# A change to a kernel

A Trainium2 kernel in Tile for eight cores. Each change is traced through the code before it is run; then its result is given, and at the end why.

## The inputs

From the reference program:

~~~python
D_MODEL = 2048
BATCH = 1
SEQ = 256
DEPTH = 1
HEAD_DIM = 128
A_HEADS = 4
A_WIDTH = A_HEADS * HEAD_DIM
A_BLOCK = 256
A_TOPK = 3
A_QCHUNK = 32
RPE_BUCKETS = 32
RPE_MAX_DIST = 128
B_HEADS = 4
B_DK = 128
B_DV = 256
B_KWIDTH = B_HEADS * B_DK
B_VWIDTH = B_HEADS * B_DV
B_LOWRANK = 16
B_GATE_NORM = 16.0
B_CHUNK = 64
C_GROUPS = 4
C_GROUP_DIM = 128
C_WIDTH = C_GROUPS * C_GROUP_DIM
C_CHUNK = 128
N_BRANCH = 3
D_FF = 4 * D_MODEL
EPS = 1e-6
NEG_INF = -1e30
IN_WIDTHS = (A_WIDTH, A_WIDTH, A_WIDTH, B_KWIDTH, B_KWIDTH, B_VWIDTH, B_VWIDTH, B_LOWRANK, C_WIDTH, C_WIDTH, D_MODEL, D_MODEL, D_MODEL)
IN_WIDTH = sum(IN_WIDTHS)
kernel_name = "hybrid_moba_gla_gmlp_block"
_first_inputs = setup_float32
_narrow_inputs = setup_float32
~~~

The reference program's inputs, by name, type and shape, before any split over the cores:

~~~text
x: bfloat16 [1, 256, 2048]
rpe_table: bfloat16 [32, 4]
norm1_g: bfloat16 [1, 2048]
w_in: bfloat16 [1, 2048, 11792]
q_norm_g: bfloat16 [1, 128]
k_norm_g: bfloat16 [1, 128]
gla_lr_w: bfloat16 [1, 16, 512]
gla_lr_b: bfloat16 [1, 512]
gla_out_g: bfloat16 [1, 256]
sg_ln_g: bfloat16 [1, 512]
sg_ln_b: bfloat16 [1, 512]
sg_w: bfloat16 [1, 4, 128, 128]
sg_b: bfloat16 [1, 4, 128]
w_br_a: bfloat16 [1, 512, 2048]
w_br_b: bfloat16 [1, 1024, 2048]
w_br_c: bfloat16 [1, 512, 2048]
w_o: bfloat16 [1, 2048, 2048]
norm2_g: bfloat16 [1, 2048]
w_ff1: bfloat16 [1, 2048, 8192]
w_ff2: bfloat16 [1, 8192, 2048]
~~~

## The kernel

This version passes the check below. Parts that the changes do not touch are left out, as marked.

~~~python
import contextlib
import math
import numpy as np
import concourse.bass as bass
from concourse import mybir
BF = mybir.dt.bfloat16
F32 = mybir.dt.float32
ACT = mybir.ActivationFunctionType
OP = mybir.AluOpType
AX = mybir.AxisListType
EPS = 1e-6
NEG = -1e30
GROUP = [list(range(8))]
C8 = ("core_a", "core_b", "hbm")
def input_shard_spec():
    return {
        "w_br_a": (None, None, C8),
        "w_br_b": (None, None, C8),
        "w_br_c": (None, None, C8),
        "w_o": (None, None, C8),
        "norm2_g": (None, C8),
        "w_ff1": (None, None, C8),
    }
# ... lines 24 to 36 left out
def kernel(tc, ins, outs):
    nc = tc.nc
    out = outs[0][0]
    w_in = ins["w_in"][0].rearrange("(k p) c -> p k c", p=128)
    c_basis = nc.inline_tensor(_bias_basis(), name="c_basis")
    scr = nc.dram_tensor("bias_scr", [2, 128, 512], BF)
    DEP = mybir.DependencyInfo(mybir.DependencyClass.Sync, mybir.DependencyReason.DATA)
    chain = []
    holds = []
    def load(dst, src, depth=4):
        d = nc.sync.dma_start(out=dst, in_=src)
        for w in holds:
            tc.add_manual_dep(d.ins, w, DEP, reason="load behind exchange")
        holds.clear()
        if len(chain) >= depth:
            tc.add_manual_dep(d.ins, chain[-depth], DEP, reason="bounded loads in flight")
        chain.append(d.ins.name)
    with contextlib.ExitStack() as st:
        st.enter_context(tc.manual_schedule(engines={mybir.EngineType.SP, mybir.EngineType.PE, mybir.EngineType.Activation, mybir.EngineType.DVE}))
        K = st.enter_context(tc.sbuf_pool(name="keep", bufs=1))
        PG = st.enter_context(tc.psum_pool(name="pg", bufs=2))
        PT = st.enter_context(tc.psum_pool(name="pt", bufs=2))
        PM = st.enter_context(tc.psum_pool(name="pm", bufs=4))
        def mmt(w=512):
            return PM.tile([128, 512], F32, name="mm")
        def gt_():
            return PG.tile([128, 512], F32, name="gg")
        def trt():
            return PT.tile([128, 8, 128], BF, name="tr")
        wbr = K.tile([128, 16, 256], BF, name="wbr")
        wo = K.tile([128, 16, 256], BF, name="wo")
        w1 = K.tile([128, 16, 1024], BF, name="w1")
        w2 = K.tile([128, 4, 2048], BF, name="w2")
        w2c = K.tile([128, 8, 4, 256], BF, name="w2c")
        gth = K.tile([128, 6, 256], BF, name="gth")
        ypay = K.tile([128, 512], BF, name="ypay")
        yall = K.tile([128, 8, 512], BF, name="yall")
        mpay = K.tile([128, 512], BF, name="mpay")
        mx_ = [K.tile([128, 2080], BF, name=f"mall{j}") for j in range(2)]
        mall = [m[:, 0:2048].rearrange("p (r c) -> p r c", r=8) for m in mx_]
        rr = [mx_[0][:].rearrange("p (r c) -> p r c", r=8), mall[1]]
        hpay = K.tile([128, 512], BF, name="hpay")
        hall = [K.tile([128, 8, 256], BF, name=f"hall{j}") for j in range(2)]
        aall = [w[:].rearrange("p (r a) b -> p r (a b)", r=8) for w in (wbr, wo)]
        fall = [yall[:, 4 * t:4 * t + 4, :].rearrange("p a (b c) -> p (a b) c", b=2) for t in range(2)]
        xo = K.tile([128, 2, 256], BF, name="xo")
        xoT = K.tile([128, 2, 256], F32, name="xoT")
        g2 = K.tile([128, 2], F32, name="g2")
        g2h = K.tile([128, 2], F32, name="g2h")
        hrow = K.tile([128, 2, 256], F32, name="hrow")
        ssq = K.tile([128, 2], F32, name="ssq")
        w1v = ins["w_ff1"][0].rearrange("(k p) c -> p k c", p=128)
        w2v = ins["w_ff2"][0].rearrange("(r m p) c -> p r m c", p=128, m=8)
        def load_w1(q):
            for b in range(4):
                load(w1[:, 4 * b:4 * b + 4, q * 256:(q + 1) * 256], w1v[:, 4 * b:4 * b + 4, q * 256:(q + 1) * 256])
        def load_w2r(m):
            for b in range(2):
                load(w2[:, m, b * 1024:(b + 1) * 1024], w2v[:, bass.ds(pid, 1), 4 + m, b * 1024:(b + 1) * 1024].rearrange("p r c -> p (r c)"), 3)
        def load_w2c(r):
            load(w2c[:, r], w2v[:, r, 0:4, bass.ds(pid * 256, 256)], 3)
        ident = K.tile([128, 128], BF, name="ident")
        g2b = K.tile([128, 2], BF, name="g2b")
        uT = K.tile([128, 256], F32, name="uT")
        identf = K.tile([128, 128], F32, name="identf")
        g1r = K.tile([16, 128], BF, name="g1r")
        tab4 = K.tile([33, 4], BF, name="tab4")
        basis = w1[0:33, 8, 0:512]
        x = w1[:, 0:4, :].rearrange("p (t a) b -> p t (a b)", t=2)
        xv = ins["x"][0].rearrange("(t p) d -> p t d", p=128)
        for c in range(4):
            load(x[:, :, c * 512:(c + 1) * 512], xv[:, :, c * 512:(c + 1) * 512])
            if c == 0:
                nc.sync.dma_start(out=g1r[:], in_=ins["norm1_g"][0, :].rearrange("(k p) -> k p", p=128))
        nc.scalar.dma_start(out=tab4[0:32, :], in_=ins["rpe_table"][:, :])
        warm = w2[:, 0, 0:512]
        nc.vector.memset(warm, 0.0)
        pid = nc.partition_id()
        mhalf = K.tile([128, 2], F32, name="mhalf")
        nc.vector.memset(mhalf[:], -0.5)
        def rsq(ap):
            nc.gpsimd.tensor_tensor(out=ap, in0=ap, in1=mhalf[:, 0:ap.shape[1]], op=OP.pow)
        ones = K.tile([128, 128], F32, name="ones")
        nc.gpsimd.memset(ones[:], 1.0)
        nc.gpsimd.affine_select(out=identf[:], in_=ones[:], pattern=[[-1, 128]], compare_op=OP.is_equal, fill=0.0, base=0, channel_multiplier=1)
        nc.vector.tensor_copy(ident[:], identf[:])
        nc.gpsimd.dma_start(out=basis, in_=c_basis[:, :])
        nc.vector.memset(tab4[32:33, :], 1.0)
        with tc.collective(replica_groups=GROUP, shared_outs=[yall[:], wbr[:], wo[:]] + [m[:] for m in mx_] + [m[:] for m in hall], sems=11) as cc:
            def post(tag, gate_full, gate_half):
                for b in range(4):
                    load(wo[:, 4 * b:4 * b + 4], ins["w_o"][0].rearrange("(k p) c -> p k c", p=128)[:, 4 * b:4 * b + 4])
                def ya(i, t):
                    return yall[:, 1 + 4 * (i // 2), (i % 2) * 256 + t * 128:(i % 2) * 256 + t * 128 + 128]
                def yb_(i, t):
                    return yall[:, 2 * (i // 2), (i % 2) * 256 + t * 128:(i % 2) * 256 + t * 128 + 128]
                def yc(g, t):
                    return yall[:, 3 + 4 * t, g * 128:(g + 1) * 128]
                with tc.sbuf_pool(name="mid" + tag, bufs=1, reuse_waits="tile") as M:
                    def merge(t):
                        acc = None
                        for gi, src, base, n in ((0, ya, 0, 4), (2, yc, 12, 4), (1, yb_, 4, 8)):
                            ps = mmt()
                            for j in range(2):
                                for k in range(n):
                                    nc.tensor.matmul(ps[:, j * 128:(j + 1) * 128], lhsT=wbr[:, base + k, j * 128:(j + 1) * 128], rhs=src(k, t), start=(k == 0), stop=(k == n - 1))
                            m = M.tile([128, 256], F32, name=f"m{gi}", bufs=2)
                            nc.vector.scalar_tensor_tensor(out=m[:], in0=gth[:, gi * 2 + t, :], scalar=1.0, in1=ps[:, 0:256], op0=OP.add, op1=OP.mult)
                            if acc is not None:
                                dst = mpay[:, t * 256:(t + 1) * 256] if gi == 1 else m[:]
                                last = nc.vector.tensor_tensor(out=dst, in0=acc[:], in1=m[:], op=OP.add)
                            acc = m
                        inc = cc.remote_dma_broadcast_einops(mall[t], mpay[:, t * 256:(t + 1) * 256], remote_sem=cc.sems[1 + t], repeat="R p f -> S p R f")
                        cc.wait_inc(cc.sems[1 + t], inc, acquire=[mall[t]])
                        return last
                    def project(t):
                        ps = mmt()
                        for j in range(2):
                            for k in range(16):
                                nc.tensor.matmul(ps[:, j * 128:(j + 1) * 128], lhsT=wo[:, k, j * 128:(j + 1) * 128], rhs=mall[t][:, k // 2, (k % 2) * 128:(k % 2) * 128 + 128], start=(k == 0), stop=(k == 15))
                        if t == 1:
                            nc.scalar.activation(out=uT[:], in_=ps[:, 0:256], func=ACT.Copy, scale=0.5)
                        for j in range(2):
                            last = nc.vector.scalar_tensor_tensor(out=hpay[:, t * 256 + j * 128:t * 256 + (j + 1) * 128], in0=ps[:, j * 128:(j + 1) * 128], scalar=g2h[:, j:j + 1], in1=xoT[:, j, t * 128:(t + 1) * 128], op0=OP.mult, op1=OP.add)
                        inc = cc.remote_dma_broadcast_einops(hall[t][:], hpay[:, t * 256:(t + 1) * 256], remote_sem=cc.sems[3 + t], repeat="R p f -> S p R f")
                        cc.wait_inc(cc.sems[3 + t], inc, acquire=[hall[t][:]])
                        return last
                    def rows(t):
                        ps = mmt()
                        for k in range(16):
                            nc.tensor.matmul(ps[:, 0:256], lhsT=mall[t][:, k // 2, (k % 2) * 128:(k % 2) * 128 + 128], rhs=wo[:, k, :], start=(k == 0), stop=(k == 15))
                        nc.vector.scalar_tensor_tensor(out=hrow[:, t, :], in0=ps[:, 0:256], scalar=0.5, in1=xo[:, t, :], op0=OP.mult, op1=OP.add)
                        hj = M.tile([128, 256], F32, name="hj")
                        nc.scalar.activation(out=hj[:], in_=hrow[:, t, :], func=ACT.Square, accum_out=ssq[:, t:t + 1])
                    gate_full(2, 1)
                    gate_half(1, 0)
                    m0 = merge(0)
                    gate_half(1, 1)
                    nc.vector.tensor_copy(g2[:], g2b[:])
                    nc.vector.tensor_scalar(out=g2h[:], in0=g2[:], scalar1=0.5, scalar2=None, op0=OP.mult)
                    pt = trt()
                    for i in range(2):
                        for j in range(2):
                            nc.tensor.transpose(pt[:, j * 2 + i, :], xo[:, i, j * 128:(j + 1) * 128], ident[:])
                    for j in range(2):
                        nc.vector.tensor_scalar(out=xoT[:, j, :], in0=pt[:, j * 2:j * 2 + 2, :].rearrange("p a b -> p (a b)"), scalar1=g2[:, j:j + 1], scalar2=None, op0=OP.mult)
                    merge(1)
                    load_w1(0)
                    holds.append(m0.ins.name)
                    load_w1(1)
                    h0 = project(0)
                    rows(0)
                    h1 = project(1)
                    holds.append(h0.ins.name)
                    load_w1(2)
                    holds.append(h1.ins.name)
                    load_w1(3)
                with tc.sbuf_pool(name="late" + tag, bufs=1, reuse_waits="tile") as L:
                    act = L.tile([128, 4, 256], BF, name="act")
                    apay = [L.tile([128, 512], BF, name=f"ap{t}") for t in range(2)]
                    pp = [L.tile([128, 8, 260 if t == 0 else 256], BF, name=f"pp{t}") for t in range(2)]
                    fpay = L.tile([128, 2, 256], BF, name="fpay")
                    tot = L.tile([128, 2], F32, name="tot")
                    st4 = L.tile([128, 4], BF, name="st4")
                    def stats():
                        ps = gt_()
                        for j in range(2):
                            nc.tensor.transpose(ps[:, j * 128:(j + 1) * 128], uT[:, j * 128:(j + 1) * 128], identf[:])
                        nc.vector.tensor_tensor(out=hrow[:, 1, :], in0=ps[:, 0:256], in1=xo[:, 1, :], op=OP.add)
                        hj = L.tile([128, 256], F32, name="hj")
                        nc.scalar.activation(out=hj[:], in_=hrow[:, 1, :], func=ACT.Square, accum_out=ssq[:, 1:2])
                        nc.vector.tensor_copy(st4[:, 0:2], ssq[:])
                        nc.vector.tensor_tensor(out=st4[:, 2:4], in0=ssq[:], in1=st4[:, 0:2], op=OP.subtract)
                        nc.vector.tensor_copy(pp[0][:, :, 256:260], st4[:].rearrange("p (o c) -> p o c", o=1).to_broadcast([128, 8, 4]))
                    def ffn1(hh, t):
                        for b in range(2):
# ... lines 213 to 217 left out
                            rl = L.tile([128, 2, 128], F32, name="rl", bufs=2)
# ... lines 219 to 224 left out
                        if hh == 0:
                            inc = cc.remote_dma_broadcast_einops(aall[t], apay[t][:], remote_sem=cc.sems[5 + t], repeat="R p f -> S p R f")
                            cc.wait_inc(cc.sems[5 + t], inc, acquire=[aall[t]])
                    for m in range(4):
                        load_w2r(m)
# ... lines 230 to 236 left out
                    red = [L.tile([128, 256], F32, name=f"red{t}") for t in range(2)]
                    for t in range(2):
# ... lines 239 to 249 left out
                        inc = cc.remote_dma_broadcast_einops(rr[t], pp[t][:], remote_sem=cc.sems[7 + t], rearrange="R p S f -> S p R f")
                        cc.wait_inc(cc.sems[7 + t], inc, acquire=[rr[t]])
                    tot4 = L.tile([128, 4], F32, name="tot4")
                    nc.vector.tensor_reduce(out=tot4[:], in_=rr[0][:, :, 256:260].rearrange("p r t -> p t r"), axis=AX.X, op=OP.add)
# ... lines 254 to 257 left out
                    for t in range(2):
# ... lines 259 to 265 left out
                        inc = cc.remote_dma_broadcast_einops(fall[t], fpay[:, t, :], remote_sem=cc.sems[9 + t], repeat="R p f -> S p R f")
                        cc.wait_inc(cc.sems[9 + t], inc, acquire=[fall[t]])
                        nc.sync.dma_start(out=ov[t], in_=fall[t])
            with tc.sbuf_pool(name="early", bufs=1) as E:
                xT = E.tile([128, 16, 256], BF, name="xT")
                wbuf = E.tile([128, 16, 1024], BF, name="wbuf")
                wg = E.tile([128, 3, 16, 256], BF, name="wg")
                rstd = E.tile([128, 2], F32, name="rstd")
                rbc = E.tile([128, 256], F32, name="rbc")
                ss4 = E.tile([128, 2, 2], F32, name="ss4")
                rb = E.tile([128, 2, 128], F32, name="rb")
                g1T = E.tile([128, 16], F32, name="g1T")
                def front(heat):
# ... lines 279 to 284 left out
                    def sq(h, i):
                        nc.scalar.activation(out=w2[:, 3, 1024:2048], in_=x[:, i, h * 1024:(h + 1) * 1024], func=ACT.Square, accum_out=ss4[:, i, h:h + 1])
                    for c in range(8):
                        if c % 2 == 0:
                            ps = trt()[:, 0:4, :]
                        else:
                            ps = PG.tile([128, 8, 128], BF, name="gg")[:, 0:4, :]
                        for kk in range(2):
                            for i in range(2):
                                nc.tensor.transpose(ps[:, kk * 2 + i, :], x[:, i, (2 * c + kk) * 128:(2 * c + kk + 1) * 128], ident[:])
                        for _ in range(1):
                            nc.tensor.matmul(wps[:, 0:128], lhsT=warm[:, 0:128], rhs=warm[:, 0:128], start=True, stop=True)
                        if c in (3, 6):
                            for kk in range(2):
                                nc.scalar.activation(out=xT[:, 2 * c + kk, :], in_=ps[:, 2 * kk:2 * kk + 2, :].rearrange("p a b -> p (a b)"), func=ACT.Copy, scale=g1T[:, 2 * c + kk:2 * c + kk + 1])
                        else:
                            nc.vector.tensor_tensor(out=xT[:, 2 * c:2 * c + 2, :], in0=ps.rearrange("p (k i) t -> p k (i t)", i=2), in1=g1T[:, 2 * c:2 * c + 2].rearrange("p (k o) -> p k o", o=1).to_broadcast([128, 2, 256]), op=OP.mult)
                        if c in (0, 4):
                            sq(0, c // 4)
                    sq(1, 0)
                    sq(1, 1)
                def finish_rstd():
                    nc.vector.tensor_tensor(out=rstd[:], in0=ss4[:, :, 0], in1=ss4[:, :, 1], op=OP.add)
                    nc.vector.tensor_scalar(out=rstd[:], in0=rstd[:], scalar1=1.0 / 2048, scalar2=EPS, op0=OP.mult, op1=OP.add)
                    rsq(rstd[:])
                    nc.vector.tensor_copy(rb[:], rstd[:].rearrange("p (i o) -> p i o", o=1).to_broadcast([128, 2, 128]))
                def rbc_mm():
                    psr = mmt()
                    for i in range(2):
                        nc.tensor.matmul(psr[:, i * 128:(i + 1) * 128], lhsT=rb[:, i, :], rhs=identf[:], start=True, stop=True)
                    return psr
                def rbc_ev(psr):
                    nc.vector.tensor_copy(rbc[:], psr[:, 0:256])
                def make_rbc():
                    rbc_ev(rbc_mm())
                def load_gates():
                    for gi in (0, 2, 1):
                        off = 5648 + 2048 * gi
                        for b in range(4):
                            load(wg[:, gi, 4 * b:4 * b + 4], w_in[:, 4 * b:4 * b + 4, bass.ds(pid * 256 + off, 256)], 4 if gi == 0 else 3)
                    load_wbr()
                    nc.sync.dma_start(out=xo[:], in_=xv[:, :, bass.ds(pid * 256, 256)])
                    nc.sync.dma_start(out=g2b[:], in_=ins["norm2_g"][0, :].rearrange("(j p) -> p j", p=128))
                def gate_mm(ps, gi, j):
                    for k in range(16):
                        nc.tensor.matmul(ps[:, 0:256], lhsT=wg[:, gi, k, j * 128:(j + 1) * 128], rhs=xT[:, k, :], start=(k == 0), stop=(k == 15))
                        yield
                def gate_ev(ps, gi, j):
                    gl = E.tile([128, 256], F32, name="gl", bufs=2)
                    nc.vector.tensor_tensor(out=gl[:], in0=ps[:, 0:256], in1=rbc[:], op=OP.mult)
                    nc.scalar.activation(out=gth[:, gi * 2:gi * 2 + 2, j * 128:(j + 1) * 128], in_=gl[:].rearrange("p (t c) -> p t c", t=2), func=ACT.Tanh, scale=0.5)
                def gate_full(gi, j):
                    ps = gt_()
                    for _ in gate_mm(ps, gi, j):
                        pass
                    gate_ev(ps, gi, j)
                def gate_half(gi, t):
                    ps = gt_()
                    ts = slice(t * 128, (t + 1) * 128)
                    for j in range(2):
                        for k in range(16):
                            nc.tensor.matmul(ps[:, j * 128:(j + 1) * 128], lhsT=wg[:, gi, k, j * 128:(j + 1) * 128], rhs=xT[:, k, ts], start=(k == 0), stop=(k == 15))
                    gl = E.tile([128, 256], F32, name="gl", bufs=2)
                    nc.vector.tensor_tensor(out=gl[:].rearrange("p (j t) -> p j t", j=2), in0=ps[:, 0:256].rearrange("p (j t) -> p j t", j=2), in1=rbc[:, ts].rearrange("p (o t) -> p o t", o=1).to_broadcast([128, 2, 128]), op=OP.mult)
                    nc.scalar.activation(out=gth[:, gi * 2 + t, :], in_=gl[:], func=ACT.Tanh, scale=0.5)
                def gate_seq():
                    seq = ((0, 0), (0, 1), (2, 0))
                    pg = [gt_() for _ in range(2)]
                    for n in range(2):
                        yield from gate_mm(pg[n], *seq[n])
                    for n in range(2):
                        gate_ev(pg[n], *seq[n])
                    pg.append(mmt())
                    yield from gate_mm(pg[2], *seq[2])
                    gate_ev(pg[2], *seq[2])
                def send_y():
                    inc = cc.remote_dma_broadcast_einops(yall[:], ypay[:], remote_sem=cc.sems[0], repeat="R p f -> S p R f")
                    cc.wait_inc(cc.sems[0], inc, acquire=[yall[:]])
                fill = []
                def pump(n=10 ** 6):
                    for _ in range(n):
                        if next(fill[0], 1) == 1:
                            break
                def start_gates():
                    fill[:] = [gate_seq()]
                def load_wbr():
                    for n, base, cnt in (("w_br_a", 0, 4), ("w_br_c", 12, 4), ("w_br_b", 4, 8)):
                        for b in range(cnt // 4):
                            load(wbr[:, base + 4 * b:base + 4 * b + 4], ins[n][0].rearrange("(k p) c -> p k c", p=128)[:, 4 * b:4 * b + 4])
                def arm_b(A):
# ... lines 375 to 378 left out
                    lrw = A.tile([16, 128], BF, name="lrw")
                    lrb16 = A.tile([128, 1], BF, name="lrb16")
                    ong = A.tile([128, 256], BF, name="ong")
# ... lines 382 to 394 left out
                    gm = A.tile([128, 2, 64], F32, name="gm")
                    nc.gpsimd.affine_select(out=gm[:].rearrange("p a b -> p (a b)"), in_=ones[:], pattern=[[1, 128]], compare_op=OP.is_ge, fill=0.0, base=0, channel_multiplier=-1)
                    nc.gpsimd.affine_select(out=gm[:, 1, :], in_=gm[:, 1, :], pattern=[[0, 64]], compare_op=OP.is_ge, fill=0.0, base=-64, channel_multiplier=1)
                    gmi = A.tile([128, 128], mybir.dt.uint32, name="gmi")
                    nc.gpsimd.tensor_copy(gmi[:], gm[:].rearrange("p a b -> p (a b)"))
                    rmask = A.tile([128, 4, 64], F32, name="rmask")
                    nc.gpsimd.memset(rmask[:], 1.0)
                    nc.gpsimd.memset(rmask[:, :, 0:1], 0.0)
                    qz = A.tile([128, 3, 128], BF, name="qz")
                    nc.gpsimd.memset(qz[:], 0.0)
                    a_sb = A.tile([128, 2, 128], BF, name="a_sb")
                    nc.gpsimd.memset(a_sb[:], 0.0)
                    lrb = A.tile([128, 1], F32, name="lrb")
                    hr = A.tile([128, 2], F32, name="hr")
# ... lines 409 to 412 left out
                    lrs = A.tile([128, 2, 16], BF, name="lrs")
                    v = A.tile([128, 2, 256], BF, name="v")
# ... lines 415 to 417 left out
                    def k_mm(k0, k1):
                        for k in range(k0, k1):
                            nc.tensor.matmul(pk[:, 0:256], lhsT=wk[:, k, :], rhs=xT[:, k, :], start=(k == 0), stop=(k == 15))
# ... lines 421 to 423 left out
                    lrT = A.tile([16, 2, 128], BF, name="lrT")
# ... lines 425 to 432 left out
                    az = A.tile([128, 256], F32, name="az")
                    mz = A.tile([128, 256], F32, name="mz")
# ... lines 435 to 439 left out
                    bc = A.tile([128, 256], F32, name="bc")
                    nc.vector.tensor_tensor_scan(out=bc[:], data0=rmask[:].rearrange("p a b -> p (a b)"), data1=mz[:], initial=0.0, op0=OP.mult, op1=OP.add)
                    ep = A.tile([128, 256], F32, name="ep")
                    en = A.tile([128, 256], F32, name="en")
                    ed = A.tile([128, 256], F32, name="ed")
                    epr = A.tile([128, 256], F32, name="epr")
# ... lines 446 to 451 left out
                    kinv = A.tile([128, 256], BF, name="kinv")
                    kend = A.tile([128, 256], BF, name="kend")
                    qd = A.tile([128, 256], BF, name="qd")
# ... lines 455 to 458 left out
                    nc.vector.tensor_tensor(out=epr[:], in0=ep[:], in1=rbc[:], op=OP.mult)
                    pq = mmt()
                    for k in range(16):
                        nc.tensor.matmul(pq[:, 0:256], lhsT=wq[:, k, :], rhs=xT[:, k, :], start=(k == 0), stop=(k == 15))
                    nc.vector.scalar_tensor_tensor(out=qd[:], in0=pq[:, 0:256], scalar=128 ** -0.5, in1=epr[:], op0=OP.mult, op1=OP.mult)
                    nc.gpsimd.tensor_copy(qz[:, 0, 64:128], qd[:, 64:128])
                    nc.gpsimd.tensor_copy(qz[:, 1, 0:64], qd[:, 128:192])
                    nc.gpsimd.tensor_copy(qz[:, 2, 64:128], qd[:, 192:256])
                    pr = [gt_() for _ in range(2)]
                    rs = A.tile([128, 2, 256], F32, name="rs")
                    rl = A.tile([128, 2, 256], F32, name="rl")
                    nc.vector.tensor_scalar(out=hr[:], in0=rstd[:], scalar1=0.5, scalar2=None, op0=OP.mult)
                    def r_mm(i, k0, k1):
                        for k in range(k0, k1):
                            nc.tensor.matmul(pr[i][:, 0:256], lhsT=xT[:, k, i * 128:(i + 1) * 128], rhs=wr[:, k, :], start=(k == 0), stop=(k == 15))
                    def r_ev(i):
                        nc.scalar.activation(out=rs[:, i, :], in_=pr[i][:, 0:256], func=ACT.Tanh, scale=hr[:, i:i + 1])
                        nc.vector.scalar_tensor_tensor(out=rl[:, i, :], in0=pr[i][:, 0:256], scalar=hr[:, i:i + 1], in1=ong[:], op0=OP.mult, op1=OP.mult)
                        nc.vector.scalar_tensor_tensor(out=rs[:, i, :], in0=rs[:, i, :], scalar=1.0, in1=rl[:, i, :], op0=OP.add, op1=OP.mult)
                    ptr = trt()
                    for i in range(2):
                        nc.tensor.transpose(ptr[:, i, :], kend[:, i * 128:(i + 1) * 128], ident[:])
                    kes = A.tile([128, 2, 128], BF, name="kes")
                    nc.vector.tensor_copy(kes[:], ptr[:, 0:2, :])
                    r_mm(0, 0, 4)
                    pa = mmt()
                    for i in range(2):
                        sl = slice(i * 128, (i + 1) * 128)
                        nc.tensor.matmul(pa[:, sl], lhsT=kinv[:, sl], rhs=qd[:, sl], start=True, stop=True)
                    for i in range(2):
                        nc.vector.copy_predicated(out=a_sb[:, i, :], mask=gmi[:], data=pa[:, i * 128:(i + 1) * 128])
                    S = [A.tile([128, 256], BF, name=f"S{c}") for c in range(3)]
                    pS = [mmt() for _ in range(3)]
                    for c in range(3):
                        ps = pS[c][:, 0:256]
                        r0 = (c % 2) * 64
                        nc.tensor.matmul(ps, lhsT=kes[r0:r0 + 64, c // 2, :], rhs=v[r0:r0 + 64, c // 2, :], start=True, stop=True)
                        if c == 0:
                            nc.vector.tensor_copy(S[0][:], ps)
                        else:
                            e = c * 64 + 63
                            nc.vector.scalar_tensor_tensor(out=S[c][:], in0=S[c - 1][:], scalar=ep[:, e:e + 1], in1=ps, op0=OP.mult, op1=OP.add)
                    r_mm(0, 4, 16)
                    oss = A.tile([128, 2], F32, name="oss")
                    yb = A.tile([128, 2, 256], BF, name="yb")
# ... lines 504 to 517 left out
                    def y_ev(i):
                        r_ev(i)
                        nc.vector.scalar_tensor_tensor(out=yb[:, i, :], in0=po[i][:, 0:256], scalar=oss[:, i:i + 1], in1=rs[:, i, :], op0=OP.mult, op1=OP.mult)
# ... lines 521 to 534 left out
                def arm_a(A):
# ... lines 536 to 538 left out
                    qg16 = A.tile([128, 2], BF, name="qg16")
# ... lines 540 to 546 left out
                    tabb = A.tile([33, 2, 128], BF, name="tabb")
                    nc.vector.tensor_copy(tabb[:], tab4[:, bass.ds(a * 2, 2)].rearrange("p (h o) -> p h o", o=1).to_broadcast([33, 2, 128]))
                    nc.scalar.preload_act_table_set("exp_and_others")
                    finish_rstd()
                    def rows(w, mid=None):
                        ps = [mmt() for _ in range(2)]
                        for k in range(16):
                            if k == 12 and mid is not None:
                                mid()
                            for i in range(2):
                                nc.tensor.matmul(ps[i][:, 0:256], lhsT=xT[:, k, i * 128:(i + 1) * 128], rhs=w[:, k, :], start=(k == 0), stop=(k == 15))
                        return ps
                    pq = rows(wq)
                    bias = A.tile([128, 2, 2, 256], BF, name="bias")
                    qkg = A.tile([128, 1], F32, name="qkg")
                    qgf = A.tile([128, 2], F32, name="qgf")
                    nc.vector.tensor_copy(qgf[:], qg16[:])
                    nc.vector.tensor_scalar(out=qkg[:], in0=qgf[:, 0:1], scalar1=qgf[:, 1:2], scalar2=128 ** -0.5, op0=OP.mult, op1=OP.mult)
                    r2 = A.tile([128, 2, 2], F32, name="r2")
                    r1 = A.tile([128, 2, 2], F32, name="r1")
# ... lines 567 to 569 left out
                    qkT = A.tile([128, 2, 2, 256], BF, name="qkT")
                    qs = A.tile([128, 2, 2, 2], F32, name="qs")
                    mh4 = A.tile([128, 4], F32, name="mh4")
                    nc.gpsimd.memset(mh4[:], -0.5)
                    def norm(qi, pq):
                        s3 = qs[:, qi]
                        s4 = s3.rearrange("p i h -> p (i h)")
                        for i in range(2):
                            for hh in range(2):
                                qj = A.tile([128, 128], F32, name="qj", bufs=2)
# ... lines 580 to 584 left out
                        qn = A.tile([128, 2, 2, 128], BF, name="qn", bufs=2)
# ... lines 586 to 588 left out
                    def flip(qi, qn):
                        pt = trt()
                        for hh in range(2):
                            for i in range(2):
                                nc.tensor.transpose(pt[:, hh * 2 + i, :], qn[:, i, hh, :], ident[:])
                        src = pt[:, 0:4, :].rearrange("p (h i) t -> p h (i t)", h=2)
                        if qi == 0:
                            nc.vector.tensor_scalar(out=qkT[:, 0], in0=src, scalar1=qkg[:], scalar2=None, op0=OP.mult)
                        else:
                            nc.scalar.copy(qkT[:, 1], src)
                    qn = norm(0, pq)
                    rrs = A.tile([128, 2, 512], BF, name="rrs")
# ... lines 601 to 610 left out
                    v = A.tile([128, 2, 256], BF, name="va")
# ... lines 612 to 614 left out
                    pT = A.tile([128, 2, 3, 128], BF, name="pT")
                    units = [(hh, i) for hh in range(2) for i in range(2)]
                    ps_ = {}
                    def score(u):
                        hh, i = units[u]
                        n = 128 * (i + 1)
                        pc = mmt()
                        nc.tensor.matmul(pc[:, 0:n], lhsT=qkT[:, 0, hh, i * 128:(i + 1) * 128], rhs=qkT[:, 1, hh, 0:n], start=True, stop=True)
                        ps_[u] = (pc, n, i, hh, A.tile([128, 256], F32, name="sc", bufs=4), A.tile([128, 2], F32, name="mx", bufs=4), A.tile([128, 256], BF, name="p", bufs=4))
                    def expo(u):
                        pc, n, i, hh, sc, mx, p = ps_[u]
                        nc.vector.tensor_tensor(out=sc[:, 0:n], in0=pc[:, 0:n], in1=bias[:, i, hh, 0:n], op=OP.add)
                        nc.vector.tensor_reduce(out=mx[:, 0:1], in_=sc[:, 0:n], axis=AX.X, op=OP.max, negate=True)
                        nc.scalar.activation(out=p[:, 0:n], in_=sc[:, 0:n], func=ACT.Exp, bias=mx[:, 0:1], accum_out=mx[:, 1:2])
                    def soft(u):
                        pc, n, i, hh, sc, mx, p = ps_[u]
                        nc.vector.reciprocal(out=mx[:, 1:2], in_=mx[:, 1:2])
                        nc.vector.tensor_scalar(out=p[:, 0:n], in0=p[:, 0:n], scalar1=mx[:, 1:2], scalar2=None, op0=OP.mult)
                    def flip_p(u):
                        pc, n, i, hh, sc, mx, p = ps_[u]
                        pt = trt()
                        for b in range(i + 1):
                            nc.tensor.transpose(pt[:, b, :], p[:, b * 128:(b + 1) * 128], ident[:])
                        nc.scalar.copy(pT[:, hh, i:2 * i + 1, :], pt[:, 0:i + 1, :])
                    def outp(hh):
                        py = mmt()
                        vs = slice(hh * 128, hh * 128 + 128)
                        nc.tensor.matmul(py[:, 0:128], lhsT=v[:, 0, vs], rhs=pT[:, hh, 0, :], start=True, stop=True)
                        nc.tensor.matmul(py[:, 128:256], lhsT=v[:, 0, vs], rhs=pT[:, hh, 1, :], start=True, stop=False)
                        nc.tensor.matmul(py[:, 128:256], lhsT=v[:, 1, vs], rhs=pT[:, hh, 2, :], start=False, stop=True)
                        return nc.vector.tensor_copy(ypay[:, hh * 256:(hh + 1) * 256], py[:, 0:256])
# ... lines 646 to 665 left out
                    outp(0)
                    flip_p(3)
                    pump(5)
                    last = outp(1)
                    send_y()
                    holds.append(last.ins.name)
                    pump()
                def arm_c(A):
                    chain.clear()
                    half = pid // 4
                    wv, wu = wbuf[:, :, 0:512], wbuf[:, :, 512:1024]
                    lng = A.tile([128, 512], BF, name="lng")
                    lnb = A.tile([128, 512], BF, name="lnb")
                    sgb = A.tile([128, 512], BF, name="sgb")
                    sgw = A.tile([128, 4, 128], BF, name="sgw")
                    for w, off in ((wv, 5136), (wu, 4624)):
                        for b in range(8):
                            load(w[:, 2 * b:2 * b + 2], w_in[:, 2 * b:2 * b + 2, off:off + 512])
                        if off == 5136:
                            nc.sync.dma_start(out=sgw[:], in_=ins["sg_w"][0].rearrange("g t s -> t g s"))
                            nc.sync.dma_start(out=lng[:], in_=ins["sg_ln_g"][0:1, :].to_broadcast([128, 512]))
                            nc.sync.dma_start(out=lnb[:], in_=ins["sg_ln_b"][0:1, :].to_broadcast([128, 512]))
                            nc.sync.dma_start(out=sgb[:], in_=ins["sg_b"].rearrange("o g t -> o (g t)").to_broadcast([128, 512]))
                    load_gates()
                    nc.scalar.preload_act_table_set("gelu_apprx_tanh_and_others")
                    xc = A.tile([128, 16, 128], BF, name="xc")
                    for b in range(4):
                        nc.vector.tensor_copy(xc[:, 4 * b:4 * b + 4], xT[:, 4 * b:4 * b + 4, bass.ds(half * 128, 128)])
                    finish_rstd()
                    rc = A.tile([128, 1], F32, name="rc")
                    nc.vector.tensor_copy(rc[:], rstd[:, bass.ds(half, 1)])
                    cm = A.tile([128, 128], F32, name="cm")
                    nc.gpsimd.affine_select(out=cm[:], in_=ones[:], pattern=[[1, 128]], compare_op=OP.is_ge, fill=0.0, base=0, channel_multiplier=-1)
                    cmi = A.tile([128, 128], mybir.dt.uint16, name="cmi")
                    nc.gpsimd.tensor_copy(cmi[:], cm[:])
                    wT = A.tile([128, 4, 128], BF, name="wT")
                    nc.gpsimd.memset(wT[:], 0.0)
                    pv = mmt()
                    for k in range(16):
                        nc.tensor.matmul(pv[:], lhsT=xc[:, k, :], rhs=wv[:, k, :], start=(k == 0), stop=(k == 15))
                    make_rbc()
                    rbcc = A.tile([128, 128], F32, name="rbcc")
                    nc.vector.tensor_copy(rbcc[:], rbc[:, bass.ds(half * 128, 128)])
                    pt = trt()
                    for g in range(4):
                        nc.tensor.transpose(pt[:, g, :], sgw[:, g, :], ident[:])
                    for g in range(4):
                        nc.vector.copy_predicated(out=wT[:, g, :], mask=cmi[:], data=pt[:, g, :])
                    gv = A.tile([128, 512], F32, name="gv")
                    mu = A.tile([128, 4], F32, name="mu")
                    nc.scalar.activation(out=gv[:], in_=pv[:], func=ACT.Gelu_apprx_tanh, scale=rc[:], accum_out=mu[:, 0:1])
                    nc.vector.tensor_scalar(out=mu[:, 1:2], in0=mu[:, 0:1], scalar1=-1.0 / 512, scalar2=None, op0=OP.mult)
                    gj = A.tile([128, 512], F32, name="gj")
                    nc.scalar.activation(out=gj[:], in_=gv[:], func=ACT.Square, bias=mu[:, 1:2], accum_out=mu[:, 2:3])
                    nc.vector.tensor_scalar(out=mu[:, 2:3], in0=mu[:, 2:3], scalar1=1.0 / 512, scalar2=EPS, op0=OP.mult, op1=OP.add)
                    rsq(mu[:, 2:3])
                    nc.vector.tensor_scalar(out=gv[:], in0=gv[:], scalar1=mu[:, 1:2], scalar2=mu[:, 2:3], op0=OP.add, op1=OP.mult)
                    nc.vector.tensor_tensor(out=gv[:], in0=gv[:], in1=lng[:], op=OP.mult)
                    vl = A.tile([128, 512], BF, name="vl")
                    nc.vector.tensor_tensor(out=vl[:], in0=gv[:], in1=lnb[:], op=OP.add)
                    pu = mmt()
                    for g in range(4):
                        for k in range(16):
                            nc.tensor.matmul(pu[:, g * 128:(g + 1) * 128], lhsT=wu[:, k, g * 128:(g + 1) * 128], rhs=xc[:, k, :], start=(k == 0), stop=(k == 15))
                    pm = mmt()
                    for g in range(4):
                        nc.tensor.matmul(pm[:, g * 128:(g + 1) * 128], lhsT=vl[:, g * 128:(g + 1) * 128], rhs=wT[:, g, :], start=True, stop=True)
                    ul = A.tile([128, 4, 128], F32, name="ul")
                    nc.vector.tensor_tensor(out=ul[:], in0=pu[:].rearrange("p (g t) -> p g t", g=4), in1=rbcc[:].rearrange("p (o t) -> p o t", o=1).to_broadcast([128, 4, 128]), op=OP.mult)
                    nc.scalar.activation(out=ul[:], in_=ul[:], func=ACT.Gelu_apprx_tanh)
                    mx = A.tile([128, 512], F32, name="mxc")
                    nc.vector.tensor_tensor(out=mx[:], in0=pm[:], in1=sgb[:], op=OP.add)
                    last = nc.vector.tensor_tensor(out=ypay[:], in0=mx[:], in1=ul[:].rearrange("p g t -> p (g t)"), op=OP.mult)
                    send_y()
                    holds.append(last.ins.name)
                    start_gates()
                    pump()
                with tc.If(pid % 2 == 0) as even:
                    with tc.sbuf_pool(name="armb", bufs=1, reuse_waits="tile") as A:
                        arm_b(A)
                    post("b", gate_full, gate_half)
                with even.Else():
                    front(0)
                    with tc.If(pid % 4 == 1) as isa:
                        with tc.sbuf_pool(name="arma", bufs=1, reuse_waits="tile") as A:
                            arm_a(A)
                        post("a", gate_full, gate_half)
                    with isa.Else():
                        with tc.sbuf_pool(name="armc", bufs=1, reuse_waits="tile") as A:
                            arm_c(A)
                        post("c", gate_full, gate_half)
~~~

## The check

Each version is built for the chip and then run in the instruction-level simulator with its race detector on. The run must end, and the outputs must be finite and agree with the reference within bounds. A version can fail by a data race, a semaphore race, a deadlock, NaN or inf, wrong values, a read of memory that it has not written, or a refusal by the build. The simulator fills memory that was never written with NaN and refuses most reads of bytes that still belong to an earlier tile. Tile gives a tile its slot at its first write; tiles of one tag take their slots in the order in which the code first writes them, while other ready work may be reordered; a deadlock over slots is found when the kernel is built.

## Change 1, to the kernel above

~~~diff
--- before.py
+++ after.py
@@ -92,11 +92,12 @@
                 load(w1[:, 4 * b:4 * b + 4, q * 256:(q + 1) * 256], w1v[:, 4 * b:4 * b + 4, q * 256:(q + 1) * 256])
         def load_w2r(m):
             for b in range(2):
-                load(w2[:, m, b * 1024:(b + 1) * 1024], w2v[:, bass.ds(pid, 1), 4 + m, b * 1024:(b + 1) * 1024].rearrange("p r c -> p (r c)"), 3)
+                load(w2[:, m, b * 1024:(b + 1) * 1024], w2v[:, bass.ds(pid, 1), 4 + m, b * 1024:(b + 1) * 1024].rearrange("p r c -> p (r c)"))
         def load_w2c(r):
-            load(w2c[:, r], w2v[:, r, 0:4, bass.ds(pid * 256, 256)], 3)
+            load(w2c[:, r], w2v[:, r, 0:4, bass.ds(pid * 256, 256)])
         ident = K.tile([128, 128], BF, name="ident")
         g2b = K.tile([128, 2], BF, name="g2b")
+        hello = K.tile([16, 8, 16], BF, name="hello")
         uT = K.tile([128, 256], F32, name="uT")
         identf = K.tile([128, 128], F32, name="identf")
         g1r = K.tile([16, 128], BF, name="g1r")
@@ -108,6 +109,7 @@
             load(x[:, :, c * 512:(c + 1) * 512], xv[:, :, c * 512:(c + 1) * 512])
             if c == 0:
                 nc.sync.dma_start(out=g1r[:], in_=ins["norm1_g"][0, :].rearrange("(k p) -> k p", p=128))
+        nc.scalar.dma_start(out=g2b[:], in_=ins["norm2_g"][0, :].rearrange("(j p) -> p j", p=128))
         nc.scalar.dma_start(out=tab4[0:32, :], in_=ins["rpe_table"][:, :])
         warm = w2[:, 0, 0:512]
         nc.vector.memset(warm, 0.0)
@@ -122,7 +124,9 @@
         nc.vector.tensor_copy(ident[:], identf[:])
         nc.gpsimd.dma_start(out=basis, in_=c_basis[:, :])
         nc.vector.memset(tab4[32:33, :], 1.0)
-        with tc.collective(replica_groups=GROUP, shared_outs=[yall[:], wbr[:], wo[:]] + [m[:] for m in mx_] + [m[:] for m in hall], sems=11) as cc:
+        with tc.collective(replica_groups=GROUP, shared_outs=[hello[:], yall[:], wbr[:], wo[:]] + [m[:] for m in mx_] + [m[:] for m in hall], sems=12) as cc:
+            inc = cc.remote_dma_broadcast_einops(hello[:], ident[0:16, 0:16], remote_sem=cc.sems[11], repeat="R p f -> S p R f")
+            cc.wait_inc(cc.sems[11], inc, acquire=[hello[:]])
             def post(tag, gate_full, gate_half):
                 for b in range(4):
                     load(wo[:, 4 * b:4 * b + 4], ins["w_o"][0].rearrange("(k p) c -> p k c", p=128)[:, 4 * b:4 * b + 4])
@@ -172,14 +176,6 @@
                     gate_half(1, 0)
                     m0 = merge(0)
                     gate_half(1, 1)
-                    nc.vector.tensor_copy(g2[:], g2b[:])
-                    nc.vector.tensor_scalar(out=g2h[:], in0=g2[:], scalar1=0.5, scalar2=None, op0=OP.mult)
-                    pt = trt()
-                    for i in range(2):
-                        for j in range(2):
-                            nc.tensor.transpose(pt[:, j * 2 + i, :], xo[:, i, j * 128:(j + 1) * 128], ident[:])
-                    for j in range(2):
-                        nc.vector.tensor_scalar(out=xoT[:, j, :], in0=pt[:, j * 2:j * 2 + 2, :].rearrange("p a b -> p (a b)"), scalar1=g2[:, j:j + 1], scalar2=None, op0=OP.mult)
                     merge(1)
                     load_w1(0)
                     holds.append(m0.ins.name)
@@ -303,6 +299,16 @@
                             sq(0, c // 4)
                     sq(1, 0)
                     sq(1, 1)
+                def own_x():
+                    nc.vector.tensor_copy(g2[:], g2b[:])
+                    nc.vector.tensor_scalar(out=g2h[:], in0=g2[:], scalar1=0.5, scalar2=None, op0=OP.mult)
+                    nc.gpsimd.tensor_copy(xo[:], x[:, :, bass.ds(pid * 256, 256)])
+                    pt = trt()
+                    for i in range(2):
+                        for j in range(2):
+                            nc.tensor.transpose(pt[:, j * 2 + i, :], xo[:, i, j * 128:(j + 1) * 128], ident[:])
+                    for j in range(2):
+                        nc.vector.tensor_scalar(out=xoT[:, j, :], in0=pt[:, j * 2:j * 2 + 2, :].rearrange("p a b -> p (a b)"), scalar1=g2[:, j:j + 1], scalar2=None, op0=OP.mult)
                 def finish_rstd():
                     nc.vector.tensor_tensor(out=rstd[:], in0=ss4[:, :, 0], in1=ss4[:, :, 1], op=OP.add)
                     nc.vector.tensor_scalar(out=rstd[:], in0=rstd[:], scalar1=1.0 / 2048, scalar2=EPS, op0=OP.mult, op1=OP.add)
@@ -321,10 +327,8 @@
                     for gi in (0, 2, 1):
                         off = 5648 + 2048 * gi
                         for b in range(4):
-                            load(wg[:, gi, 4 * b:4 * b + 4], w_in[:, 4 * b:4 * b + 4, bass.ds(pid * 256 + off, 256)], 4 if gi == 0 else 3)
+                            load(wg[:, gi, 4 * b:4 * b + 4], w_in[:, 4 * b:4 * b + 4, bass.ds(pid * 256 + off, 256)])
                     load_wbr()
-                    nc.sync.dma_start(out=xo[:], in_=xv[:, :, bass.ds(pid * 256, 256)])
-                    nc.sync.dma_start(out=g2b[:], in_=ins["norm2_g"][0, :].rearrange("(j p) -> p j", p=128))
                 def gate_mm(ps, gi, j):
                     for k in range(16):
                         nc.tensor.matmul(ps[:, 0:256], lhsT=wg[:, gi, k, j * 128:(j + 1) * 128], rhs=xT[:, k, :], start=(k == 0), stop=(k == 15))
@@ -475,6 +479,7 @@
                         nc.scalar.activation(out=rs[:, i, :], in_=pr[i][:, 0:256], func=ACT.Tanh, scale=hr[:, i:i + 1])
                         nc.vector.scalar_tensor_tensor(out=rl[:, i, :], in0=pr[i][:, 0:256], scalar=hr[:, i:i + 1], in1=ong[:], op0=OP.mult, op1=OP.mult)
                         nc.vector.scalar_tensor_tensor(out=rs[:, i, :], in0=rs[:, i, :], scalar=1.0, in1=rl[:, i, :], op0=OP.add, op1=OP.mult)
+                    own_x()
                     ptr = trt()
                     for i in range(2):
                         nc.tensor.transpose(ptr[:, i, :], kend[:, i * 128:(i + 1) * 128], ident[:])
@@ -669,23 +674,26 @@
                     last = outp(1)
                     send_y()
                     holds.append(last.ins.name)
+                    own_x()
                     pump()
                 def arm_c(A):
                     chain.clear()
                     half = pid // 4
                     wv, wu = wbuf[:, :, 0:512], wbuf[:, :, 512:1024]
-                    lng = A.tile([128, 512], BF, name="lng")
-                    lnb = A.tile([128, 512], BF, name="lnb")
-                    sgb = A.tile([128, 512], BF, name="sgb")
+                    lng = gt_()
+                    lnb = gt_()
+                    cst = A.tile([1, 3, 512], BF, name="cst")
+                    one1 = A.tile([1, 128], BF, name="one1")
+                    nc.vector.memset(one1[:], 1.0)
                     sgw = A.tile([128, 4, 128], BF, name="sgw")
                     for w, off in ((wv, 5136), (wu, 4624)):
                         for b in range(8):
                             load(w[:, 2 * b:2 * b + 2], w_in[:, 2 * b:2 * b + 2, off:off + 512])
                         if off == 5136:
                             nc.sync.dma_start(out=sgw[:], in_=ins["sg_w"][0].rearrange("g t s -> t g s"))
-                            nc.sync.dma_start(out=lng[:], in_=ins["sg_ln_g"][0:1, :].to_broadcast([128, 512]))
-                            nc.sync.dma_start(out=lnb[:], in_=ins["sg_ln_b"][0:1, :].to_broadcast([128, 512]))
-                            nc.sync.dma_start(out=sgb[:], in_=ins["sg_b"].rearrange("o g t -> o (g t)").to_broadcast([128, 512]))
+                            nc.sync.dma_start(out=cst[:, 0, :], in_=ins["sg_ln_g"][0:1, :])
+                            nc.sync.dma_start(out=cst[:, 1, :], in_=ins["sg_ln_b"][0:1, :])
+                            nc.sync.dma_start(out=cst[:, 2, :], in_=ins["sg_b"].rearrange("o g t -> o (g t)"))
                     load_gates()
                     nc.scalar.preload_act_table_set("gelu_apprx_tanh_and_others")
                     xc = A.tile([128, 16, 128], BF, name="xc")
@@ -723,6 +731,10 @@
                     nc.vector.tensor_tensor(out=gv[:], in0=gv[:], in1=lng[:], op=OP.mult)
                     vl = A.tile([128, 512], BF, name="vl")
                     nc.vector.tensor_tensor(out=vl[:], in0=gv[:], in1=lnb[:], op=OP.add)
+                    sgb = mmt()
+                    for n, z in enumerate((lng, lnb, sgb)):
+                        nc.tensor.matmul(z[:], lhsT=one1[:], rhs=cst[:, n, :], start=True, stop=True)
+                    own_x()
                     pu = mmt()
                     for g in range(4):
                         for k in range(16):
@@ -734,7 +746,8 @@
                     nc.vector.tensor_tensor(out=ul[:], in0=pu[:].rearrange("p (g t) -> p g t", g=4), in1=rbcc[:].rearrange("p (o t) -> p o t", o=1).to_broadcast([128, 4, 128]), op=OP.mult)
                     nc.scalar.activation(out=ul[:], in_=ul[:], func=ACT.Gelu_apprx_tanh)
                     mx = A.tile([128, 512], F32, name="mxc")
-                    nc.vector.tensor_tensor(out=mx[:], in0=pm[:], in1=sgb[:], op=OP.add)
+                    nc.vector.tensor_copy(mx[:], pm[:])
+                    nc.vector.tensor_tensor(out=mx[:], in0=mx[:], in1=sgb[:], op=OP.add)
                     last = nc.vector.tensor_tensor(out=ypay[:], in0=mx[:], in1=ul[:].rearrange("p g t -> p (g t)"), op=OP.mult)
                     send_y()
                     holds.append(last.ins.name)
~~~

### Trace

1. Hunks in order.
 - Hunk 1: `load_w2r` and `load_w2c` drop depth 3 for the default 4; a new keep tile `hello` [16, 8, 16] BF takes 256 bytes per partition.
 - Hunk 2: the `g2b` load goes to the start, on the scalar queue.
 - Hunk 3: `sems` goes from 11 to 12, `hello` joins `shared_outs`, and a broadcast of `ident[0:16, 0:16]` with a wait on `cc.sems[11]` is added.
 - Hunk 4: `post` loses the `g2`, `g2h`, `xoT` work and one `trt()`.
 - Hunk 5: `own_x` does that work and copies `xo` from `x` on GpSimd.
 - Hunk 6: the gate loads get depth 4; the `xo` and late `g2b` DMAs go.
 - Hunks 7 and 8: `own_x()` in `arm_b` and `arm_a`.
 - Hunk 9: in `arm_c`, `lng` and `lnb` become PSUM tiles from `gt_()` (tag gg, 2 slots); `cst` [1, 3, 512] and `one1` [1, 128] are new; the three broadcast DMAs become one-row DMAs.
 - Hunk 10: `sgb = mmt()`, three matmuls into `lng`, `lnb`, `sgb`, then `own_x()`.
 - Hunk 11: the sum into `mx` is split into a copy and an add.

2. Load depth. Does depth 4 break an order? `chain[-4]` only bounds the loads in flight. The data order of each destination is tracked per tile, and `holds` is still consumed by the next load. Nothing read depends on depth 3.

3. `g2b`. It is written once, by the scalar-queue DMA, before the `tc.If`. Its only printed reader is `nc.vector.tensor_copy(g2[:], g2b[:])` in `own_x`, later in the code. The bytes are 128 partitions by 2 elements, the same pattern as the removed load. The writer precedes the read under the same name.

4. The hello broadcast. Each core sends a [16, 16] payload; "R p f -> S p R f" yields [16, 8, 16] at each destination, which matches `hello`. The indices in use were 0, 1–2, 3–4, 5–6, 7–8 and 9–10; the new one is 11, below `sems=12`. It has one increment and one wait. The source `ident` is written by `nc.vector.tensor_copy(ident[:], identf[:])` just above and is never rewritten in the printed lines. Every core executes it, because it stands outside the `tc.If`. No printed line reads `hello`, so its content cannot alter an output.

5. `own_x` and the lifetime of `x`. `x` is `w1[:, 0:4, :]`. Could `load_w1(0)` overwrite it before the GpSimd copy? `load_w1` writes `w1[:, 0:4, 0:256]` first, in `post`, which follows each arm in code. All three arms call `own_x()` before `post`, so the write after the read is an ordinary tile dependency. `basis` is in `w1[:, 8]`, apart from `x`. GpSimd reads and writes only SBUF here, which the Trainium skill's PSUM page requires of that engine. Columns `bass.ds(pid * 256, 256)` end at 2048 for pid 7, which is inside `x`. Output shape [128, 2, 256] equals `xo`.

6. Readers of `xo`, `xoT` and `g2h`. `project` reads `g2h` and `xoT`; `rows` and `stats` read `xo`. Apart from the transposes of `xo` in `own_x` itself, all lie in `post`, after an `own_x()` on each of the branches b, a and c. The transposes use `pt[:, 0..3, :]` of the tr tag, 2 slots, and the two DVE reads free it. In `arm_b` the next tr tile, `ptr`, is first written after `pt`; no cycle appears. Removing the block from `post` takes away no wait on which `merge(1)` rests.

7. Space. The keep pool sums to about 120,492 bytes plus 256 for `hello`. The printed early tiles take 67,672 plus 2,048 for `gl`. `arm_c` takes xc 4,096, cst 3,072, one1 256, sgw 1,024, rc 4, cm 512, cmi 256, wT 1,024, rbcc 512, gv 2,048, mu 16, gj 2,048, vl 1,024, ul 2,048, mxc 2,048, or 19,988. The total on the `arm_c` path is about 210,456 of the about 208 KiB usable, so the printed tiles of that path fit. Lines 279 to 284 in `front` are left out and may hold more tiles; the growth is 512 bytes, since `cst` equals the three old tiles together.

8. Legality of the new matmuls. lhsT [1, 128] and rhs [1, 512] both start at partition 0 in BF; the output is [128, 512] F32, 2,048 bytes, exactly one bank. `start=True` clears the bits in that bank only. `gv * lng` and `gv + lnb` each have one PSUM input, and so does the add of `sgb` after the copy of `pm`. The Trainium skill's PSUM page limits a VectorE instruction to one PSUM tensor input, and the split in hunk 11 respects that.

9. Who writes `lng` before its first read? In `arm_c` after the change, the sequence in code is:
 - `lng = gt_()` and `lnb = gt_()`, which write nothing;
 - the DMAs into `cst[:, 0..2, :]`, which do not touch `lng`;
 - `nc.vector.tensor_tensor(out=gv[:], in0=gv[:], in1=lng[:], op=OP.mult)`;
 - `nc.vector.tensor_tensor(out=vl[:], in0=gv[:], in1=lnb[:], op=OP.add)`;
 - `sgb = mmt()`, and only now `nc.tensor.matmul(z[:], lhsT=one1[:], rhs=cst[:, n, :], ...)` for n = 0 (`lng`), 1 (`lnb`), 2 (`sgb`).
 
 The two reads precede the two writes. Could the scheduler put the matmuls first? Dependencies follow code order: the matmul at n = 0 is a write after the read of `lng`, so it is held behind the multiply instead of feeding it.

10. What the read meets. `lng` has had no write, hence no slot of its own under the rule of first write. Whatever gg bank it is bound to holds either bytes that belonged to an earlier gg tile, such as those of `front` (`PG.tile([128, 8, 128], BF, name="gg")`), or bytes nobody wrote. Both are a read of memory that does not hold this tile's data. The removed DMAs into SBUF `lng` and `lnb` were the writers in the passing code, and no printed line replaces them before the reads. Cores with pid % 4 == 3 run this, so it happens on every schedule.

11. Other points in `arm_c`. `sgb` is written at n = 2 and read only in the later add into `mx`, so it is in order. The gg slots are wanted again by `start_gates()`, after the last use of `lng` and `lnb`; no slot cycle arises there.

12. Weighing. Steps 2 to 8 and 11 show no fault in the printed lines. Step 9 is certain: scale and shift of the layer norm are read before the broadcasts that make them. NaN or wrong values would be consequences; the read of an unwritten tile comes first. A refusal at build of a tile read without a write is the nearest alternative. The forecast is a read of never-written memory at `in1=lng[:]`.

Verdict before the run: it reads memory that it has not written, or goes out of bounds (chance of passing: 2 in 100).

### Result

The version read memory that it had not written, or went out of bounds.

~~~text
concourse.bass_interp.WorkerFailure: Worker process crashed during simulation: 8 (exit code 1)
Worker 8 raised RuntimeError: Attempt to read data for psum tensor gg_2560 (id: 129) accessed memory that's potentially conflicting with
- gg_1402 (line 287, id: 70)
~~~

## Why change 1 failed

Another version passed the same check. Against the failing version:

~~~diff
--- before.py
+++ after.py
@@ -712,6 +712,9 @@
                     for k in range(16):
                         nc.tensor.matmul(pv[:], lhsT=xc[:, k, :], rhs=wv[:, k, :], start=(k == 0), stop=(k == 15))
                     make_rbc()
+                    sgb = mmt()
+                    for n, z in enumerate((lng, lnb, sgb)):
+                        nc.tensor.matmul(z[:], lhsT=one1[:], rhs=cst[:, n, :], start=True, stop=True)
                     rbcc = A.tile([128, 128], F32, name="rbcc")
                     nc.vector.tensor_copy(rbcc[:], rbc[:, bass.ds(half * 128, 128)])
                     pt = trt()
@@ -731,9 +734,6 @@
                     nc.vector.tensor_tensor(out=gv[:], in0=gv[:], in1=lng[:], op=OP.mult)
                     vl = A.tile([128, 512], BF, name="vl")
                     nc.vector.tensor_tensor(out=vl[:], in0=gv[:], in1=lnb[:], op=OP.add)
-                    sgb = mmt()
-                    for n, z in enumerate((lng, lnb, sgb)):
-                        nc.tensor.matmul(z[:], lhsT=one1[:], rhs=cst[:, n, :], start=True, stop=True)
                     own_x()
                     pu = mmt()
                     for g in range(4):
~~~

In `arm_c` the change makes `lng = gt_()` and `lnb = gt_()` PSUM tiles of tag gg, and only the loop `for n, z in enumerate((lng, lnb, sgb)):` fills them. The failing version runs that loop after `in1=lng[:], op=OP.mult` and `in1=lnb[:], op=OP.add`. Program order therefore makes both reads come first and holds the matmuls behind them.

The bank still holds an earlier gg tile, so `gg_2560` (likely `lng`, read first) conflicts with `gg_1402`. The four hunks ahead of it move lines by +1, +1, +2 and -8, and so "line 287" falls on `PG.tile([128, 8, 128], BF, name="gg")` in `front`. The rule is the check's own: most reads of bytes that still belong to an earlier tile are refused.

In the kernel before the change, the same two reads were protected by the broadcast DMAs into SBUF `lng` and `lnb`. The repair's hunk 1 puts the three matmuls after `make_rbc()`, before the reads; hunk 2 deletes the late copy. That is a cure, since the reads then meet the broadcast rows.

A chip would be harmed too (not run): the Trainium skill's PSUM page says nothing resets PSUM data, so `gv` would be scaled and shifted by leftover bytes on the cores with pid 3 and 7.

The trace in hindsight. The forecast was right, by the right cause. Steps 9 and 10 decided it: both reads precede the writing matmuls, and the slot holds another gg tile, likely one of `front`'s transpose tiles. For the read it reports, the message shows the first of step 10's two alternatives, bytes that belonged to an earlier gg tile.

Step 1 miscounts the hunks: the diff has ten. What it calls hunk 9 is the rest of hunk 8, and its hunks 10 and 11 (the latter named again in step 8) are hunks 9 and 10; their contents are described rightly.

Step 4 is false in "It has one increment and one wait": with `repeat=` each of 8 senders adds 2 to every receiver's `remote_sem`, 16 in all, or 32 for a Shared destination; `cc.wait_inc`, as called here, executes nothing itself.

Step 7's sums recount to 120,492, 67,672, 19,988 and 210,456 bytes, but rest on left-out lines 279 to 284, as it says. The passing version keeps the hello broadcast, `own_x` and depth 4, so the doubts of steps 2 to 6 close for the simulator.

To carry over. When a constant moves from a DMA-filled SBUF tile to a PSUM tile filled by a matmul, check that the filling matmul stands before every reader in code order, since a later write is only held behind the read.
